# A change to a kernel

A Trainium2 kernel in raw Bass. Each change is traced through the code before it is run; then its result is given, and at the end why.

## The inputs

From the reference program:

~~~python
D_MODEL = 1024
BATCH = 1
SEQ = 1024
DEPTH = 2
DEC_BATCH = 8
DEC_SEQ = 4
PAST_LEN = 2048
PAGE_SIZE = 128
HEAD_DIM = 128
SB_HEADS = 12
BRANCH_WIDTH = 1536
MEM_HEADS = 4
MEM_WIDTH = 512
MIX_WIDTH = 2048
MEM_LEN = 256
POOL_WINDOWS = (2, 4, 8, 16)
POOL_GROUPS = 4
POOL_GROUP_WIDTH = 384
POOL_STATE_LEN = 15
POOL_IN_WIDTH = 4096
SB_IN_WIDTH = 7168
SB_BIAS_INIT = -7.0
Q_BLOCK = 128
RMS_EPS = 1e-6
N_POOL_LAYERS = (DEPTH + 1) // 2
N_SB_LAYERS = DEPTH // 2
kernel_name = "hybrid_pool_stickbreak_memory_decode_step"
_drawn_inputs = setup_inputs
def setup_inputs(seed: int = 0) -> dict:
    key = jax.random.key(seed)
    ks = jax.random.split(key, 21)
    f32 = jnp.float32
    n_pages = PAST_LEN // PAGE_SIZE
    n_used = DEC_BATCH * n_pages
    n_phys = n_used + n_used // 4
    def nrm(k, shape, scale=1.0):
        return jax.random.normal(k, shape, f32) * scale
    page_table = jax.random.permutation(ks[7], n_phys)[:n_used].reshape(DEC_BATCH, n_pages).astype(jnp.int32)
    return {
        "x_prompt": nrm(ks[0], (BATCH, SEQ, D_MODEL)),
        "x_sample": nrm(ks[1], (DEC_BATCH, DEC_SEQ, D_MODEL)),
        "cache_mem_k": nrm(ks[2], (DEPTH, DEC_BATCH, MEM_LEN, MEM_HEADS, HEAD_DIM)),
        "cache_mem_v": nrm(ks[3], (DEPTH, DEC_BATCH, MEM_LEN, MEM_HEADS, HEAD_DIM)),
        "state_pool": nrm(ks[4], (N_POOL_LAYERS, DEC_BATCH, POOL_STATE_LEN, BRANCH_WIDTH)),
        "cache_sb_k": nrm(ks[5], (N_SB_LAYERS, n_phys, PAGE_SIZE, SB_HEADS, HEAD_DIM)),
        "cache_sb_v": nrm(ks[6], (N_SB_LAYERS, n_phys, PAGE_SIZE, SB_HEADS, HEAD_DIM)),
        "page_table": page_table,
        "mem_prompt": nrm(ks[8], (BATCH, MEM_LEN, D_MODEL)),
        "norm_g": 1.0 + nrm(ks[9], (DEPTH, D_MODEL), 0.05),
        "w_in_pool": nrm(ks[10], (N_POOL_LAYERS, D_MODEL, POOL_IN_WIDTH), D_MODEL ** -0.5),
        "w_pool_grp": nrm(ks[11], (N_POOL_LAYERS, POOL_GROUPS, POOL_GROUP_WIDTH, POOL_GROUP_WIDTH), POOL_GROUP_WIDTH ** -0.5),
        "pool_scale": 1.0 + nrm(ks[12], (N_POOL_LAYERS, BRANCH_WIDTH), 0.05),
        "w_in_sb": nrm(ks[13], (N_SB_LAYERS, D_MODEL, SB_IN_WIDTH), D_MODEL ** -0.5),
        "sb_bias": SB_BIAS_INIT + nrm(ks[19], (N_SB_LAYERS, SB_HEADS), 0.3),
        "mem_norm_g": 1.0 + nrm(ks[14], (DEPTH, D_MODEL), 0.05),
        "w_mem_kv": nrm(ks[15], (DEPTH, D_MODEL, 2 * MEM_WIDTH), D_MODEL ** -0.5),
        "mem_q_g": 1.0 + nrm(ks[16], (DEPTH, HEAD_DIM), 0.05),
        "mem_k_g": 1.0 + nrm(ks[17], (DEPTH, HEAD_DIM), 0.05),
        "w_out": nrm(ks[18], (DEPTH, MIX_WIDTH, D_MODEL), MIX_WIDTH ** -0.5),
    }
def setup_inputs(seed=0):
    import zlib
    import numpy as np
    out = dict(_drawn_inputs(seed))
    spreads = {}
    factors = {'cache_sb_k': 3.065, 'pool_scale': 2.769, 'sb_bias': 8.0, 'mem_q_g': 8.0}
    for name, (base, spread) in spreads.items():
        noise = np.random.default_rng([zlib.crc32(name.encode()), seed]).standard_normal(out[name].shape)
        drawn = base * np.exp(spread * noise) if base else spread * noise
        out[name] = __import__('jax').numpy.asarray(drawn.astype(out[name].dtype))
    for name, factor in factors.items():
        out[name] = (out[name] * factor).astype(out[name].dtype)
    return out
~~~

## The kernel

This version passes the check below. Parts that the changes do not touch are left out, as marked.

~~~python
from contextlib import ExitStack
import concourse.bass as bass
from concourse import mybir
F32 = mybir.dt.float32
F32R = mybir.dt.float32r
I32 = mybir.dt.int32
ALU = mybir.AluOpType
ACT = mybir.ActivationFunctionType
AX_X = mybir.AxisListType.X
P = 128
D = 1024
KD = D // P
SEQ = 1024
NB_S, T_S = 8, 4
SAMPLES = NB_S * T_S
# ... lines 16 to 18 left out
TILES = SEQ // P
# ... lines 20 to 22 left out
MH = 4
# ... lines 24 to 36 left out
class Kit:
# ... lines 38 to 45 left out
    def sem(self, name):
        handle = self.nc.alloc_semaphore(name=self.tag + name)
        self.sems.append(handle)
        return handle
# ... lines 50 to 60 left out
def high_ahead(act, c, n, cols):
    act.wait_ge(c["ahead_loaded"], 16 * (n + 1))
    act.activation(c["w_hi"][:, :, 0:cols], c["w"][:, :, 0:cols], ACT.Copy).then_inc(c["ahead_hi"], 1)
# ... lines 64 to 67 left out
def setup_phase(nc, c, A):
    with ExitStack() as ctx:
# ... lines 70 to 75 left out
        bank = k.ps("bank", 2)
        loaded, made, turned, kept, steps = (k.sem(n) for n in ("loaded", "made", "turned", "kept", "steps"))
# ... lines 78 to 113 left out
                pe.transpose(bank[0][:, 0:NV], rows[0:NV, :], c["ident"][0:NV, 0:NV])
                pe.matmul(bank[1][:, 0:2 * HD + HEADS], c["ones"][0:1, :], row0[:, :], start=True,
                          stop=True).then_inc(turned, 1)
            @block.vector
            def _(dve):
                dve.wait_ge(steps, 3)
                dve.tensor_copy(posf[:, :], pos[:, :]).then_inc(kept, 1)
                dve.wait_ge(kept, 1)
                dve.reciprocal(rec[:, :], posf[:, :]).then_inc(kept, 1)
                dve.wait_ge(kept, 2)
                for g, w in enumerate(WINDOWS):
                    dve.tensor_scalar(c["short"][:, g, :], rec[:, :], float(w), 1.0, ALU.mult, ALU.max).then_inc(kept, 1)
                dve.wait_ge(turned, 1)
                dve.tensor_copy(c["vec"][:, :], bank[0][:, 0:NV]).then_inc(kept, 1)
                dve.tensor_copy(c["rowb"][:, :], bank[1][:, 0:2 * HD + HEADS]).then_inc(kept, 1)
                dve.wait_ge(made, 5)
                dve.tensor_scalar(c["neg_new"][:, :], c["keep_new"][:, :], 1.0, -NEG, ALU.subtract,
                                  ALU.mult).then_inc(kept, 1)
def norm_phase(nc, c, A, hT_hi, hT_lo, source, i):
    with ExitStack() as ctx:
        k = Kit(nc, ctx, f"n{i}_")
        grow = k.sb("grow", [P, D])
        x = k.sb("x", [P, TILES + 1, D])
        xn = k.sb("xn", [P, 2, D])
        junk = k.sb("junk", [P, D])
        ss = k.sb("ss", [P, 4 * (TILES + 1)])
        bank = k.ps("bank", 4)
        loaded = [k.sem(f"loaded{i}") for i in range(TILES + 1)]
        squared, mean, root, inv, normed, turned, hi, lo = (
            k.sem(n) for n in ("squared", "mean", "root", "inv", "normed", "turned", "hi", "lo"))
        gained = k.sem("gained")
        four = lambda t: t.rearrange("p (k m) -> p k m", k=4)
        N = TILES + 1
        col = lambda what, t: ss[:, what * N + t:what * N + t + 1]
        tok = lambda t: t * P if t < TILES else LAST
        with nc.Block() as block:
            @block.sync
            def _(sp):
                for t in range(N):
                    if t == 4:
                        load_ahead(sp, c, 0, A["w_in_sb"][0][:, 0:KU])
                    if t == 1:
                        sp.dma_start(grow[:, :], A["norm_g"][i].partition_broadcast(P)).then_inc(gained, 16)
                    pieces = source(t)
                    for r0, r1, src in pieces:
                        sp.dma_start(x[r0:r1, t, :], src).then_inc(loaded[t], 32 // len(pieces))
            @block.scalar
            def _(act):
                def evacuate(t):
                    for q in range(2):
                        act.wait_ge(turned, 2 * t + q + 1)
                        if t == N - 1 and q == 0:
                            act.wait_ge(lo, 2 * t)
                        act.activation(hT_hi[:, 4 * q:4 * q + 4, tok(t):tok(t) + P], four(bank[2 * (t % 2) + q][:, :]),
                                       ACT.Copy).then_inc(hi, 1)
                for t in range(N):
                    act.wait_ge(loaded[t], 32)
                    if t >= 1:
                        act.wait_ge(squared, t)
                    act.activation(junk[:, :], x[:, t, :], ACT.Square, accum_out=col(0, t)).then_inc(squared, 1)
                    act.wait_ge(mean, t + 1)
                    act.activation(col(2, t), col(1, t), ACT.Sqrt).then_inc(root, 1)
                    if t >= 1:
                        evacuate(t - 1)
                    if t == 3:
                        high_ahead(act, c, 0, KU)
                evacuate(N - 1)
            @block.vector
            def _(dve):
                def rest(t):
                    for q in range(2):
                        dve.wait_ge(hi, 2 * t + q + 1)
                        dve.tensor_tensor(hT_lo[:, 4 * q:4 * q + 4, tok(t):tok(t) + P], four(bank[2 * (t % 2) + q][:, :]),
                                          hT_hi[:, 4 * q:4 * q + 4, tok(t):tok(t) + P].bitcast(F32),
                                          ALU.subtract).then_inc(lo, 1)
                for t in range(N):
                    dve.wait_ge(squared, t + 1)
                    dve.tensor_scalar(col(1, t), col(0, t), 1.0 / D, EPS, ALU.mult, ALU.add).then_inc(mean, 1)
                    dve.wait_ge(root, t + 1)
                    dve.reciprocal(col(3, t), col(2, t)).then_inc(inv, 1)
                    dve.wait_ge(inv, t + 1)
                    if t >= 2:
                        dve.wait_ge(turned, 2 * t - 2)
                    if t == 0:
                        dve.wait_ge(gained, 16)
                    dve.scalar_tensor_tensor(out=xn[:, t % 2, :], in0=x[:, t, :], scalar=col(3, t), in1=grow[:, :],
                                             op0=ALU.mult, op1=ALU.mult).then_inc(normed, 1)
                    if t >= 1:
                        rest(t - 1)
                    if t == 3:
                        low_ahead(dve, c, 0, KU)
                rest(N - 1)
# ... lines 206 to 216 left out
def front_phase(nc, c, A, O, S, hT_hi, hT_lo, source):
    with ExitStack() as ctx:
# ... lines 219 to 224 left out
        ss = k.sb("ss", [P, 4 * (TILES + 1)])
# ... lines 226 to 237 left out
        bank = k.ps("bank", 4)
        mb = k.ps("mb", 2)
        kb = k.ps("kb", 2)
        xl = [k.sem(f"xl{n}") for n in range(NX)]
        wl = [k.sem(f"wl{n}") for n in range(2)]
        s = {n: k.sem(n) for n in (
            "gl squared mean root inv normed turned hi lo ml msq mmean mroot minv mnormed mturned mkept whi wlo thi tlo "
            "made ksq kmean kroot kinv kout kturned ktev vout stored").split()}
        N = TILES + 1
        col = lambda what, t: ss[:, what * N + t:what * N + t + 1]
        tok = lambda t: t * P if t < TILES else LAST
        four = lambda t: t.rearrange("p (k m) -> p k m", k=4)
        after = {1: [("A", 0)], 2: [("W", 0)], 3: [("W", 1), ("T", 0)], 4: [("P", 0), ("W", 2), ("P", 1)],
                 5: [("K", 0), ("P", 2), ("W", 3)], 6: [("P", 3), ("W", 4), ("V", 0)],
                 7: [("W", 5), ("T", 1), ("P", 4), ("P", 5), ("W", 6)],
                 8: [("K", 1), ("P", 6), ("W", 7), ("X", 0), ("P", 7), ("V", 1)]}
        with nc.Block() as block:
# ... lines 255 to 305 left out
            def _(act):
                def evacuate(t):
                    for q in range(2):
# ... lines 309 to 311 left out
                        act.activation(hT_hi[:, 4 * q:4 * q + 4, tok(t):tok(t) + P], four(bank[2 * (t % 2) + q][:, :]),
                                       ACT.Copy).then_inc(s["hi"], 1)
# ... lines 314 to 320 left out
                def weights(q):
# ... lines 322 to 324 left out
                    act.activation(w_hi[q % 2][:, :, :], w[q % 2][:, :, :], ACT.Copy).then_inc(s["whi"], 1)
# ... lines 326 to 345 left out
                def values(i):
                    if i:
                        act.wait_ge(s["stored"], 5 * 16)
                    for j in range(MJ):
                        act.wait_ge(s["made"], 8 * i + 7 + j)
                        act.activation(mv[:, j, :], mb[j][:, :], ACT.Copy).then_inc(s["vout"], 1)
# ... lines 352 to 497 left out
def pool_phase(nc, c, A, O, S, hT_hi, hT_lo):
    with ExitStack() as ctx:
# ... lines 500 to 514 left out
        bank = k.ps("bank", 6)
        aux = k.ps("aux", 2)
        wl = [k.sem(f"wl{i}") for i in range(2)]
        names = ("whi wlo wgl uready uevac stl zeroed sturned pooled mixed mready sums tailt tailc stored "
                 "ystored carried").split()
        s = {n: k.sem(n) for n in names}
# ... lines 521 to 531 left out
        with nc.Block() as block:
# ... lines 533 to 559 left out
            def _(act):
                def part(j):
# ... lines 562 to 564 left out
                    act.activation(w_hi[j % 2][:, :, :], w[j % 2][:, :, :], ACT.Copy).then_inc(s["whi"], 1)
                part(1)
                act.wait_ge(s["zeroed"], 1)
                for g in range(GROUPS):
# ... lines 569 to 571 left out
                    for m in range(GB):
                        for n in range(NT):
# ... lines 574 to 576 left out
                            ins = act.activation(up[:, m, HIST + n * TT:HIST + n * TT + cols], b[:, 0:cols], ACT.Copy)
                            if n == NT - 1:
                                act.activation(un[:, m, :], b[:, cols:TT], ACT.Copy)
                                ins = act.activation(us[:, m, :, HIST:SX], b[:, cols:TT].rearrange(
                                    "p (b t) -> p b t", t=T_S), ACT.Copy)
# ... lines 582 to 706 left out
def memory_attention_phase(nc, c, A, O, S, yT, i, w_src, q0, g0, hT_hi, hT_lo, hctx, following):
    with ExitStack() as ctx:
# ... lines 709 to 715 left out
        BL, BG = 4, NB_S // 4
        CT = BG * MH * T_S
        qpad = k.sb("qpad", [P, NB_S, MH, CT])
        sqs = k.sb("sqs", [P, R])
        mk = c["w"][:, :, :].rearrange("p k n -> p (k n)").rearrange("p (b j n) -> p b j n", b=3, j=MJ)
        NC = TILES * MH + 1
        bank = k.ps("bank", 8)
        wl = [k.sem(f"wl{n}") for n in range(2)]
        kl = [k.sem(f"kl{n}") for n in range(3)]
        names = "ktr own whi wlo ready evac squares padded sqready".split()
        s = {n: k.sem(n) for n in names}
# ... lines 727 to 730 left out
        with ExitStack() as wctx:
# ... lines 732 to 767 left out
            def _(act):
                def part(j):
# ... lines 770 to 772 left out
                    act.activation(w_hi[j % 2][:, :, :], w[j % 2][:, :, :], ACT.Copy).then_inc(s["whi"], 1)
                part(1)
                for blk in range(2 * MH):
                    for n in range(NT):
                        act.wait_ge(s["ready"], 3 * blk + n + 1)
                        src = bank[(blk % 2) * 3 + n][:, 0:TT]
                        if blk < MH:
                            ins = act.activation(qT[:, blk, unit(n)], src, ACT.Copy)
# ... lines 781 to 822 left out
        vl = [k.sem(f"vl{n}") for n in range(BL)]
        names = ("msq mean root inv rs kev ksc score mxs nbs ex rec nrm nrmP "
                 "kevD tr ptA ptD pv ym smx snb sex srec snrm str_ spt spv sve sel sym stored").split()
        s.update({n: k.sem(n) for n in names})
        def turned_probs(act, t):
# ... lines 828 to 830 left out
            act.activation(pT[:, 0:2, :, :], bank[4][:, :].rearrange("p (h j q) -> p h j q", h=2, j=MJ),
                           ACT.Copy).then_inc(s["ptA"], 1)
        with nc.Block() as block:
            @block.sync
            def _(sp):
# ... lines 836 to 849 left out
                sp.wait_ge(s["ym"], TILES - 1)
# ... lines 851 to 853 left out
                sp.wait_ge(s["ym"], TILES)
# ... lines 855 to 857 left out
            def _(act):
                act.wait_ge(s["mean"], 1)
                act.activation(st[:, 1, :], st[:, 0, :], ACT.Sqrt).then_inc(s["root"], 1)
                for b in range(NB_S):
# ... lines 862 to 864 left out
                    act.activation(mkT[:, b % BL, 2:4, :], bank[(5, 1)[b % 2]][:, :].rearrange("p (h m) -> p h m", h=2), ACT.Identity,
                                   scale=c["vec"][:, 44 + i:45 + i]).then_inc(s["kev"], 1)
# ... lines 867 to 879 left out
                for t in range(TILES):
                    turned_probs(act, t)
                    if t + 2 < TILES:
                        exponentials(t + 2)
                    if t == 1:
                        act.wait_ge(s["str_"], 1)
                        act.activation(psT[:, :, :], bank[7][:, MEM:2 * MEM].rearrange("p (j r) -> p j r", j=MJ),
                                       ACT.Copy).then_inc(s["spt"], 1)
                    if t in (3, 5):
                        g = (t - 3) // 2
                        act.wait_ge(s["spv"], g + 1)
                        act.activation(vev[:, g, :], bank[7][:, :], ACT.Copy).then_inc(s["sve"], 1)
                    following.high(act, t)
            @block.vector
            def _(dve):
# ... lines 895 to 943 left out
                for t in range(TILES):
# ... lines 945 to 949 left out
                    if t + 1 < TILES:
                        weights(t + 1)
                    if t + 2 < TILES:
                        maxima(t + 2)
                    if t == TILES - 1:
# ... lines 955 to 960 left out
            def _(gp):
                for t in range(TILES):
# ... lines 963 to 967 left out
            def _(pe):
                pe.wait_ge(s["sqready"], BG * MH)
                for t in range(TILES):
# ... lines 971 to 977 left out
                def turn_keys(b):
                    pe.wait_ge(kl[b % 3], 16 * (b // 3 + 1))
                    if b >= 2:
                        pe.wait_ge(s["kev"], b - 1)
# ... lines 982 to 989 left out
                def sample_scores(g):
                    pe.wait_ge(s["kev"], BL * (g + 1))
                    pe.wait_ge(s["kevD"], BL * (g + 1))
                    for h in range(MH):
                        for l in range(BL):
                            ins = pe.matmul(bank[7][l * CT:(l + 1) * CT, 0:MEM], qpad[:, g * BL + l, h, :], mkT[:, l, h, :],
# ... lines 996 to 1014 left out
                def sample_values(g):
# ... lines 1016 to 1020 left out
                    for j in range(MJ):
                        for l in range(BL):
                            ins = pe.matmul(bank[7][l * CT:(l + 1) * CT, :], psT[:, j, l * CT:(l + 1) * CT], mv[:, l, j, :],
# ... lines 1024 to 1035 left out
                pe.wait_ge(s["kev"], NB_S)
# ... lines 1037 to 1039 left out
                for t in range(TILES):
# ... lines 1041 to 1049 left out
                    else:
                        pe.wait_ge(s["kev"], NB_S)
# ... lines 1052 to 1058 left out
                    if t + 2 < TILES:
# ... lines 1060 to 1069 left out
                    if t == TILES - 2:
# ... lines 1071 to 1082 left out
class OutAhead:
    def __init__(self, nc, ctx, c, A, S, i, arena):
        self.k, self.c, self.A, self.S, self.i, self.arena = Kit(nc, ctx, f"of{i}_", "right"), c, A, S, i, arena
        self.order = list(range(KM)) if i == 0 else list(range(10)) + [12, 13, 14, 15, 10, 11]
        self.early, self.late = [([(0, 4), (4, 8), (8, 12)], (12, 16)), ([(0, 5), (5, 10), (12, 16)], (10, 12))][i]
    def allocate(self):
# ... lines 1089 to 1097 left out
        self.wl = [k.sem(f"wl{n}") for n in range(RAW)]
        self.samples = arena.samples
        self.whi, self.wlo, self.yl, self.yhi, self.ylo, self.sl, self.gated = (
            k.sem(n) for n in ("whi", "wlo", "yl", "yhi", "ylo", "sl", "gated"))
# ... lines 1102 to 1119 left out
        if n < SPLIT:
            self.weights(sp, n)
        elif n < SPLIT + len(self.early):
            self.rows(sp, self.early[n - SPLIT], self.yl)
            if n == SPLIT:
                self.sample_rows(sp, HEADS, KM)
        else:
            for at in range(SPLIT, RAW):
                self.weights(sp, at)
    def high(self, act, t):
        n = t - 2
        if 0 <= n < SPLIT:
            act.wait_ge(self.wl[n], 16)
            act.activation(self.w_hi[n][:, :], self.w[n], ACT.Copy).then_inc(self.whi, 1)
        if SPLIT <= n < SPLIT + len(self.early):
            act.wait_ge(self.yl, 16 * len(self.early))
            a, b = self.early[n - SPLIT]
            act.activation(self.y_hi[:, a:b, :], self.y[:, a:b, :], ACT.Copy).then_inc(self.yhi, 1)
    def low(self, dve, t):
        n = t - 2
        if 0 <= n < SPLIT:
            dve.wait_ge(self.whi, n + 1)
            dve.tensor_tensor(self.w_lo[n][:, :], self.w[n], self.w_hi[n][:, :].bitcast(F32), ALU.subtract
                              ).then_inc(self.wlo, 1)
        if SPLIT <= n < SPLIT + len(self.early):
            dve.wait_ge(self.yhi, n - SPLIT + 1)
            a, b = self.early[n - SPLIT]
            dve.tensor_tensor(self.y_lo[:, a:b, :], self.y[:, a:b, :], self.y_hi[:, a:b, :].bitcast(F32), ALU.subtract
                              ).then_inc(self.ylo, 1)
def out_phase(nc, c, A, yT, i, source, target, sample_in, sample_out, begun):
    with ExitStack() as ctx:
        k = Kit(nc, ctx, f"o{i}_")
        w, wl, y = begun.w, begun.wl, begun.y
        w_hi = begun.w_hi + [k.sb(f"w_hi{n}", [P, D], F32R) for n in range(SPLIT, KM)]
        w_lo = begun.w_lo + [k.sb(f"w_lo{n}", [P, D], F32R) for n in range(SPLIT, KM)]
        y_hi = [begun.y_hi, k.sb("y_hi1", [P, KM, P], F32R)]
        y_lo = [begun.y_lo, k.sb("y_lo1", [P, KM, P], F32R)]
        x = k.sb("x", [P, 2, D])
        CT = P // SAMPLES
        DC = D // CT
        xs = k.sb("xs", [P, DC])
        bank = k.ps("bank", 4)
        sbank = k.ps("sbank")
        xl = [k.sem(f"xl{n}") for n in range(2)]
        ol = [k.sem(f"ol{n}") for n in range(2)]
        s = {n: k.sem(n) for n in "yl yhi ylo ready added xsl made sadded stored".split()}
        N = TILES
        tok = lambda t: t * P
        part_of = lambda t: slice(0, KM) if t else slice(*begun.late)
        with nc.Block() as block:
            @block.sync
            def _(sp):
                def load_x(t):
                    if t >= 2:
                        sp.wait_ge(ol[t % 2], 16 * (t // 2))
                    sp.dma_start(x[:, t % 2, :], source(t)).then_inc(xl[t % 2], 16)
                def load_y(t):
                    sp.wait_ge(s["ylo"], t)
                    sp.dma_start(y[:, :, :], yT[:, :, tok(t):tok(t) + P].rearrange("k p t -> p k t")).then_inc(s["yl"], 16)
                    load_x(t)
                begun.rows(sp, begun.late, s["yl"])
                if i == 0:
                    begun.sample_rows(sp, HEADS, KM)
                for at in range(RAW, KM):
                    sp.wait_ge(begun.wlo, at - RAW + 1)
                    sp.wait_ge(s["made"], at - RAW + 1)
                    begun.weights(sp, at)
                    if at == 2 * RAW:
                        load_y(1)
                load_x(0)
                for m in range(CT):
                    sp.dma_start(xs[m * SAMPLES:(m + 1) * SAMPLES, :], sample_in[:, m * DC:(m + 1) * DC]
                                 ).then_inc(s["xsl"], 16)
                for t in range(N):
                    sp.wait_ge(s["added"], 2 * t + 2)
                    sp.dma_start(target(t), x[:, t % 2, :]).then_inc(ol[t % 2], 16)
                    if t + 2 < N:
                        load_y(t + 2)
                    if t == 1:
                        sp.wait_ge(s["sadded"], 1)
                        for m in range(CT):
                            sp.dma_start(sample_out[:, m * DC:(m + 1) * DC], xs[m * SAMPLES:(m + 1) * SAMPLES, :]
                                         ).then_inc(s["stored"], 16)
                sp.wait_ge(s["stored"], 16 * CT)
                for n in range(2):
                    sp.wait_ge(ol[n], 16 * ((N - n + 1) // 2))
            @block.scalar
            def _(act):
                def part(t):
                    act.wait_ge(s["yl"], 16 * (t + 1))
                    if t >= 2:
                        act.wait_ge(s["ready"], 2 * (t - 1))
                    r = part_of(t)
                    act.activation(y_hi[t % 2][:, r, :], y[:, r, :], ACT.Copy).then_inc(s["yhi"], 1)
                for at in range(SPLIT, KM):
                    if at == RAW:
                        part(0)
                    if at == KM - 3:
                        part(1)
                    act.wait_ge(wl[at % RAW], 16 * (at // RAW + 1))
                    act.activation(w_hi[at][:, :], w[at % RAW], ACT.Copy).then_inc(begun.whi, 1)
                for t in range(2, N):
                    part(t)
            @block.vector
            def _(dve):
                def rest(t):
                    dve.wait_ge(s["yhi"], t + 1)
                    r = part_of(t)
                    dve.tensor_tensor(y_lo[t % 2][:, r, :], y[:, r, :], y_hi[t % 2][:, r, :].bitcast(F32),
                                      ALU.subtract).then_inc(s["ylo"], 1)
                for at in range(SPLIT, KM):
                    if at == RAW:
                        rest(0)
                    if at == KM - 3:
                        rest(1)
                    dve.wait_ge(begun.whi, at + 1)
                    dve.tensor_tensor(w_lo[at][:, :], w[at % RAW], w_hi[at][:, :].bitcast(F32), ALU.subtract
                                      ).then_inc(begun.wlo, 1)
                for t in range(N):
                    if t and t + 1 < N:
                        rest(t + 1)
                    if t == 1:
                        dve.wait_ge(s["xsl"], 16 * CT)
                        dve.wait_ge(s["made"], KM)
                        dve.tensor_tensor(xs[:, :], sbank[:, 0:DC], xs[:, :], ALU.add).then_inc(s["sadded"], 1)
                    dve.wait_ge(xl[t % 2], 16 * (t // 2 + 1))
                    for half in range(2):
                        dve.wait_ge(s["ready"], 2 * t + half + 1)
                        a = x[:, t % 2, half * 512:(half + 1) * 512]
                        dve.tensor_tensor(a, bank[2 * (t % 2) + half][:, :], a, ALU.add).then_inc(s["added"], 1)
            @block.tensor
            def _(pe):
                def sample_product(at):
# ... lines 1253 to 1260 left out
                    for m in range(CT):
# ... lines 1262 to 1285 left out
def in_phase(nc, c, A, O, S, hT_hi, hT_lo):
    with ExitStack() as ctx:
# ... lines 1288 to 1292 left out
        krows = k.sb("krows", [P, 2, TILES, P])
# ... lines 1294 to 1296 left out
        CT = P // SAMPLES
        VC = KU // CT
        hs = k.sb("hs", [P, KD, SAMPLES])
        vs = k.sb("vs", [P, 4, VC])
        bank = k.ps("bank", 6)
        aux = k.ps("aux", 2)
        wl = [k.sem(f"wl{n}") for n in range(2)]
        sl = [k.sem(f"sl{n}") for n in range(2)]
        kl = [k.sem(f"kl{n}") for n in range(2)]
        vl = [k.sem(f"vl{n}") for n in range(VR)]
        s = {n: k.sem(n) for n in "whi wlo ready evac turned rowed vready vevac whole smade sevac sstored".split()}
# ... lines 1308 to 1314 left out
        N = TILES
# ... lines 1316 to 1326 left out
        with nc.Block() as block:
# ... lines 1328 to 1350 left out
            def _(gp):
                for u in range(VU):
# ... lines 1353 to 1357 left out
                    if t == 2:
                        gp.wait_ge(s["sevac"], j + 1)
                        dst = O["sbv_s"][0].rearrange("b t h d -> (b t) (h d)")
                        for m in range(CT):
                            gp.dma_start(dst[:, j * KU + m * VC:j * KU + (m + 1) * VC],
                                         vs[m * SAMPLES:(m + 1) * SAMPLES, j, :]).then_inc(s["sstored"], 16)
                gp.wait_ge(s["sstored"], 16 * 4 * CT)
# ... lines 1365 to 1370 left out
            def _(act):
                def part(j):
# ... lines 1373 to 1377 left out
                    act.activation(w_hi[j % 2][:, :, :], w[j % 2][:, :, :], ACT.Copy).then_inc(s["whi"], 1)
                part(1)
                for b, (kind, h) in enumerate(blocks):
                    for n in range(NT):
# ... lines 1382 to 1386 left out
                        act.activation(stage[:, b % 2, unit(n)], bank[(b % 2) * 3 + n][:, 0:TT],
                                       ACT.Silu if kind == "gate" else ACT.Copy).then_inc(s["evac"], 1)
# ... lines 1389 to 1432 left out
            def _(pe):
# ... lines 1434 to 1460 left out
                for u in range(VU):
                    j, t = 12 + u // N, u % N
                    if t == 0:
# ... lines 1464 to 1466 left out
                        for kk in range(KD):
                            for m in range(CT):
# ... lines 1469 to 1479 left out
HH = HEADS // 2
# ... lines 1481 to 1486 left out
class StickAhead:
    def __init__(self, nc, ctx, c, A, O, S, arena, out):
        self.arena, self.out = arena, out
        self.k, self.c, self.A, self.O, self.S = Kit(nc, ctx, "bf_", "right"), c, A, O, S
    def allocate(self):
# ... lines 1492 to 1502 left out
        self.kl = [k.sem(f"kl{n}") for n in range(NK)]
        self.vl = [k.sem(f"vl{n}") for n in range(NV)]
        self.paged, self.scored, self.rest, self.queried, self.added = (
            k.sem(n) for n in ("paged", "scored", "rest", "queried", "added"))
    def allocate_rest(self, k):
        self.vpage += [k.sb(f"vpage{n}", [P, BW]) for n in range(NV - 2, NV)]
        self.gh = k.sb("gh", [P, 2, SEQ])
        self.vh = k.sb("vh", [P, 2, TILES, HD])
# ... lines 1511 to 1527 left out
        A, S = self.A, self.S
# ... lines 1529 to 1540 left out
        O, S = self.O, self.S
# ... lines 1542 to 1551 left out
def stick_phase(nc, c, A, O, S, begun):
    Q = P // PG
    QW = PG * T_S
    GC = HEADS * QW
    BC = 2 * GC
    UR = HH * QW
    CT = 32
    QP = PG * CT + QW
    TP = 8
    VT, VM = P // CT, HEADS // (P // CT)
# ... lines 1562 to 1618 left out
    with ExitStack() as ctx:
# ... lines 1620 to 1637 left out
        kev = k.sb("kev", [UR, 4, P])
# ... lines 1639 to 1651 left out
        krow = k.ps("krow")
        vout = k.ps("vout")
        s = {n: k.sem(n) for n in (
            "sph spo tris zero biased qb zr zev nab ee el spr tri tsub ax pvd oev ktr kr rev kdone dzev dnab dee dl dspr "
            "rs rr dc dt dax vdone ve sel so nz nzev nx ne nln nm nsr nt na nout gsl").split()}
        kl, vl = begun.kl, begun.vl
        hl = [k.sem(f"hl{n}") for n in range(2)]
        gl = [k.sem(f"gl{n}") for n in range(2)]
        wl = [k.sem(f"wl{n}") for n in range(2)]
        ys = [k.sem(f"ys{n}") for n in range(2)]
# ... lines 1662 to 1668 left out
        with nc.Block() as block:
# ... lines 1670 to 1697 left out
            def _(gp):
# ... lines 1699 to 1721 left out
                def queries(i):
                    if i >= 2:
                        gp.wait_ge(s["kr"], 8 * (i - 1))
                    for half in range(2):
                        place = qd[:, i % 2, half * HH * QP:(half + 1) * HH * QP].rearrange("p (h w) -> p h w", w=QP)
                        place = place[:, :, 0:PG * CT].rearrange("p h (f c) -> p h f c", c=CT)
# ... lines 1728 to 1769 left out
                    gp.dma_start(S["yT1"][h, :, 0:SEQ], gh[:, h % 2, :]).then_inc(ys[h % 2], 16)
                for n in range(2):
                    gp.wait_ge(ys[n], 16 * HEADS // 2)
            @block.scalar
            def _(act):
                def evacuate(t):
                    h, ch, kb, q0, n, diag, first, last = steps[t]
                    act.wait_ge(s["zr"], t + 1)
                    if t >= 3:
                        act.wait_ge(s["tsub"], t - 2)
                    if t >= 2:
                        act.wait_ge(s["spr"], t - 1)
                    bias_h = c["rowb"][:, 2 * HD + h:2 * HD + h + 1]
                    act.activation(soft[:, t % 2, 0:n], zbank[t % 2][:, 0:n], ACT.Abs, bias=bias_h, scale=SCALE
                                   ).then_inc(s["nab"], 1)
                    act.activation(z[:, t % 3, 0:n], zbank[t % 2][:, 0:n], ACT.Identity, bias=bias_h, scale=SCALE
                                   ).then_inc(s["zev"], 1)
                def log_part(t):
                    n = steps[t][4]
                    act.wait_ge(s["nab"], t + 1)
                    act.activation(soft[:, t % 2, 0:n], soft[:, t % 2, 0:n], ACT.Exp, scale=-1.0).then_inc(s["ee"], 1)
                    act.wait_ge(s["ee"], t + 1)
                    act.activation(soft[:, t % 2, 0:n], soft[:, t % 2, 0:n], ACT.Ln, bias=1.0).then_inc(s["el"], 1)
                def step(t):
                    if t + 2 < NSTEP:
                        log_part(t + 2)
                    n = steps[t][4]
                    act.wait_ge(s["tsub"], t + 1)
                    act.activation(a[:, t % 3, 0:n], a[:, t % 3, 0:n], ACT.Exp).then_inc(s["ax"], 1)
                    if t + 2 < NSTEP:
                        high(t + 2)
                    if t + 3 < NSTEP:
                        evacuate(t + 3)
                def high(t):
                    n = steps[t][4]
                    act.wait_ge(s["spr"], t + 1)
                    if t >= 3:
                        act.wait_ge(s["tri"], t - 1)
                    act.activation(spl_hi[:, t % 3, 0:n], spl[:, 0:n], ACT.Copy).then_inc(s["sph"], 1)
                def rows_out(u):
                    act.wait_ge(s["kr"], u + 1)
                    if u >= 4:
                        act.wait_ge(s["kdone"], u - 3)
                    act.activation(kev[:, u % 4, :], krow[0:UR, 0:P], ACT.Copy).then_inc(s["rev"], 1)
                def softplus(b):
                    act.wait_ge(s["dnab"], b + 1)
                    act.activation(dx[:, :], dx[:, :], ACT.Exp).then_inc(s["dee"], 1)
                    act.wait_ge(s["dee"], b + 1)
                    act.activation(dx[:, :], dx[:, :], ACT.Ln, bias=1.0).then_inc(s["dl"], 1)
                def weights(b):
                    act.wait_ge(s["dt"], b + 1)
                    if b >= 2:
                        act.wait_ge(s["vdone"], 8 * (b - 1))
                    for i in range(2):
                        g = 3 - 2 * (b % 2) - i
                        place = daw[:, :, :].rearrange("p x c -> p (x c)")[:, PG * g * VR:PG * (g + 1) * VR]
                        place = place.rearrange("p (y c) -> p y c", c=CT)[:, :, 0:VM * TP]
                        act.activation(place.rearrange("p y (m t) -> p y m t", t=TP)[:, :, :, 0:T_S],
                                       dz[:, b % 2, (g % 2) * GC:(g % 2 + 1) * GC].rearrange(
                                           "p (m y t) -> p y m t", m=VM, t=T_S), ACT.Exp).then_inc(s["dax"], 1)
                def values_out(i):
                    act.wait_ge(s["vdone"], PAGES * (i + 1))
                    if i:
                        act.wait_ge(s["sel"], i)
                    act.activation(vev[:, :], vout[:, 0:VC], ACT.Copy).then_inc(s["ve"], 1)
                act.preload_act_table_set("natural_log_exp_and_others")
                evacuate(0)
                evacuate(1)
                log_part(0)
                log_part(1)
                high(0)
                high(1)
                evacuate(2)
                for e in order:
                    if e[0] == "P":
                        step(e[1])
                    if e[0] == "O" and e[1] >= 3:
                        act.wait_ge(s["kr"], NU)
                        out.high(act, e[1] - 1)
                    if e == ("N", 0):
                        act.wait_ge(s["nx"], 1)
                        act.activation(xn[:, :, :], xn[:, :, :], ACT.Exp).then_inc(s["ne"], 1)
                        act.wait_ge(s["ne"], 1)
                        act.activation(xn[:, :, :], xn[:, :, :], ACT.Ln, bias=1.0).then_inc(s["nln"], 1)
                    if e == ("N", 2):
                        act.wait_ge(s["nt"], 1 + HEADS)
                        act.activation(an[:, :, :], an[:, :, :], ACT.Exp).then_inc(s["na"], 1)
# ... lines 1857 to 2028 left out
            def _(pe):
# ... lines 2030 to 2036 left out
                                    start=True, stop=not diag, skip_group_check=True)
                    if diag:
                        if t == 0:
                            pe.wait_ge(s["tris"], 2)
                        ins = pe.matmul(zbank[t % 2][:, 0:P], ident_r[:, :], neg_r[:, :], start=False, stop=True,
                                        skip_group_check=True)
                    ins.then_inc(s["zr"], 1)
                def values(t):
                    h, ch, kb, q0, n, diag, first, last = steps[t]
                    pe.wait_ge(s["ax"], t + 1)
                    if first and 2 * h + ch:
                        pe.wait_ge(s["oev"], 2 * h + ch)
                    if first and ch == 0:
                        pe.wait_ge(wl[h % 2] if h else begun.rest, 16 * ((h + 1) // 2) if h else 32)
                    pe.matmul(obank[:, 512 - n:512], vh[:, h % 2, kb, :], a[:, t % 3, 0:n], start=first, stop=last,
                              skip_group_check=True).then_inc(s["pvd"], 1)
                def step(t):
                    if t + 3 < NSTEP:
                        scores(t + 3)
                    if t:
                        pe.wait_ge(s["tsub"], t)
                    n, first, last = steps[t][4], steps[t][6], steps[t][7]
                    if t and not steps[t - 1][7]:
                        m = steps[t - 1][4]
                        pe.matmul(cbank[:, 512 - m:512], before_r[:, :], spl_hi[:, (t - 1) % 3, 0:m], start=False,
                                  stop=False, skip_group_check=True)
                        pe.matmul(cbank[:, 512 - m:512], before_r[:, :], spl_lo[:, (t - 1) % 3, 0:m], start=False,
                                  stop=False, skip_group_check=True)
                    if t == 0:
                        pe.wait_ge(s["tris"], 4)
                    pe.wait_ge(s["sph"], t + 1)
                    pe.matmul(cbank[:, 512 - n:512], suffix_r[:, :], spl_hi[:, t % 3, 0:n], start=first, stop=False,
                              skip_group_check=True)
                    pe.wait_ge(s["spo"], t + 1)
                    pe.matmul(cbank[:, 512 - n:512], suffix_r[:, :], spl_lo[:, t % 3, 0:n], start=False, stop=False,
                              skip_group_check=True).then_inc(s["tri"], 1)
                    if t:
                        values(t - 1)
                def unit(u, odd):
                    i, half = u // 8, u % 2
                    if odd == 0:
                        pe.wait_ge(s["ktr"], PG * (u + 1))
                        pe.wait_ge(s["qb"], 2 * PG * i + PG * (half + 1))
                        if u:
                            pe.wait_ge(s["rev"], u)
                    for f in range(PG):
                        for pair in range(HH // 2):
                            h = 2 * pair + odd
                            at = (half * HH + h) * QP - odd * QW + f * CT
                            ins = pe.matmul(krow[pair * CT:(pair + 1) * CT, 0:P],
                                            qd[:, i % 2, at:at + CT], kt[u % 2][:, h, f, :],
                                            start=odd == 0 and f == 0, stop=odd == 1 and f == PG - 1)
                    if odd:
                        ins.then_inc(s["kr"], 1)
                def turned(u):
                    b = u // 4
                    g, half = group(u)
                    pe.wait_ge(s["rev"], u + 1)
                    if u % 4 == 0:
                        if b >= 2:
                            pe.wait_ge(s["dt"], b - 1)
                        elif b == 1:
                            pe.wait_ge(s["nt"], 1)
                    place = sbank[b % 2][:, (g % 2) * GC:(g % 2 + 1) * GC].rearrange(
                        "p (m x n t) -> p n m x t", m=VM, x=PG, n=VT)[:, half * VT // 2:(half + 1) * VT // 2]
                    pick = c["ident"][0:UR, 0:UR].rearrange("p (n m c t) -> p n m c t", m=VM, c=P // Q, t=T_S)
                    for x in range(PG):
                        for cc in range(P // Q):
                            ins = pe.matmul(place[cc * Q:(cc + 1) * Q, :, :, x, :], kev[:, u % 4, x * Q:(x + 1) * Q],
                                            pick[:, :, :, cc, :], start=True, stop=True)
                    ins.then_inc(s["kdone"], 1)
                def sums(b):
                    pe.wait_ge(s["dzev"], b + 1)
                    pe.wait_ge(s["dspr"], b + 1)
                    pe.matmul(sbank[b % 2][:, 0:BC], c["suffix"][:, :], dsp[:, b % 2, :], start=True, stop=False)
                    pe.wait_ge(s["rr"], b + 1)
                    pe.matmul(sbank[b % 2][:, 0:BC], c["ones"][:, :], dr[:, b % 2, :], start=False, stop=True
                              ).then_inc(s["dc"], 1)
                def page(n):
                    i, at = value_page(n)
                    pe.wait_ge(vl[n % NV], 16 * (n // NV + 1))
                    if n % 4 == 0:
                        pe.wait_ge(s["dax"], n // 4 + 1)
                    if n == 0:
                        pe.wait_ge(s["nout"], 1)
                    elif n % PAGES == 0:
                        pe.wait_ge(s["so"], i)
                    for m in range(VT):
                        ins = pe.matmul(vout[m * CT:(m + 1) * CT, 0:VC], daw[:, at, m * CT:(m + 1) * CT],
                                        vpage[n % NV][:, m * VC:(m + 1) * VC], start=n % PAGES == 0,
                                        stop=n % PAGES == PAGES - 1)
                    ins.then_inc(s["vdone"], 1)
                def select(i):
# ... lines 2130 to 2140 left out
                            ins = pe.matmul(sbank[1][0:SAMPLES, h * SAMPLES:(h + 1) * SAMPLES], kn[:, h, :], qn[:, h, :],
                                            start=True, stop=True)
                        ins.then_inc(s["nz"], 1)
                    if m == 2:
                        pe.wait_ge(s["nm"], 1 + HEADS)
                        pe.matmul(sbank[1][0:SAMPLES, 0:NC_], c["suffix"][0:SAMPLES, 0:SAMPLES],
                                  nsp[0:SAMPLES, :, :].rearrange("p h t -> p (h t)"), start=True, stop=True
                                  ).then_inc(s["nz"], 1)
                    if m == 3:
                        pe.wait_ge(s["na"], 1)
                        for h in range(HEADS):
                            ins = pe.matmul(vout[:, h * SAMPLES:(h + 1) * SAMPLES], vn[:, h * HD:(h + 1) * HD], an[:, h, :],
                                            start=True, stop=True)
                        ins.then_inc(s["nz"], 1)
                for t in range(3):
                    scores(t)
                for e in order:
                    if e[0] == "P":
                        step(e[1])
                    if e[0] == "K":
                        unit(e[1], e[2])
                    if e[0] == "T":
                        turned(e[1])
                    if e[0] == "C":
                        sums(e[1])
                    if e[0] == "V":
                        page(e[1])
                    if e[0] == "S":
                        select(e[1])
                    if e[0] == "N":
                        new_tokens(e[1])
                    if e == ("P", NSTEP - 1):
                        values(NSTEP - 1)
def program(nc, A, O):
    S = {n: nc.dram_tensor(f"scratch_{n}", shape, F32, kind="Internal").ap() for n, shape in (
        ("yT0", (16, P, T)), ("yT1", (16, P, T)), ("x1", (T, D)), ("qT", (HEADS, P, T)), ("kT", (HEADS, P, T)),
        ("gT", (HEADS, P, T)), ("mkT", (2, P, MH * MEM)))}
    with ExitStack() as ctx:
        k = Kit(nc, ctx, "c_")
        c = {"ident": k.sb("ident", [P, P]), "ones": k.sb("ones", [P, P]), "suffix": k.sb("suffix", [P, P]),
             "before": k.sb("before", [P, P]), "neg": k.sb("neg", [P, P]),
             "keep_new": k.sb("keep_new", [SAMPLES, SAMPLES]), "neg_new": k.sb("neg_new", [SAMPLES, SAMPLES]),
             "short": k.sb("short", [P, GROUPS, 16]), "vec": k.sb("vec", [P, 46]),
             "rowb": k.sb("rowb", [P, 2 * HD + HEADS])}
        setup_phase(nc, c, A)
        def x_rows(t):
            if t < TILES:
                return [(0, P, A["x_prompt"][0, t * P:(t + 1) * P, :])]
            return [(0, P - SAMPLES, A["x_prompt"][0, LAST:SEQ, :]),
                    (P - SAMPLES, P, A["x_sample"].rearrange("b t d -> (b t) d"))]
        def x1_rows(t):
            return [(0, P, S["x1"][t * P:(t + 1) * P, :])] if t < TILES else [(0, P, S["x1"][LAST:T, :])]
        flat = lambda a: a.rearrange("b t d -> (b t) d")
        tile = lambda t: slice(t * P, (t + 1) * P)
        ends = ((lambda t: A["x_prompt"][0, tile(t), :], lambda t: S["x1"][tile(t), :], flat(A["x_sample"]), S["x1"][SEQ:T, :]),
                (lambda t: S["x1"][tile(t), :], lambda t: O["y_prompt"][0, tile(t), :], S["x1"][SEQ:T, :], flat(O["y_sample"])))
        for i in range(2):
            with ExitStack() as lctx:
                c["w"] = Kit(nc, lctx, f"l{i}_", "right").sb("w", [P, KD, KU])
                arena = Arena(nc, lctx, c, i)
                out = OutAhead(nc, lctx, c, A, S, i, arena)
                sctx = lctx.enter_context(ExitStack())
                with ExitStack() as hctx:
                    kh = Kit(nc, hctx, f"h{i}_", "right")
                    hT_hi = kh.sb("hT_hi", [P, KD, T], F32R)
                    hT_lo = kh.sb("hT_lo", [P, KD, T], F32R)
                    c["w_hi"], c["w_lo"] = (kh.sb(n, [P, KD, KU], F32R) for n in ("w_hi", "w_lo"))
                    c["ahead_loaded"], c["ahead_hi"], c["ahead_lo"] = (
                        kh.sem(n) for n in ("ahead_loaded", "ahead_hi", "ahead_lo"))
                    if i == 0:
                        front_phase(nc, c, A, O, S, hT_hi, hT_lo, x_rows)
                        pool_phase(nc, c, A, O, {"yT": S["yT0"]}, hT_hi, hT_lo)
                        w_in, q0, following = A["w_in_pool"][0], 2 * BW, out
                    else:
                        norm_phase(nc, c, A, hT_hi, hT_lo, x1_rows, i)
                        in_phase(nc, c, A, O, S, hT_hi, hT_lo)
                        w_in, q0, following = A["w_in_sb"][0], 4 * BW, StickAhead(nc, sctx, c, A, O, S, arena, out)
                    with ExitStack() as mctx:
                        km = Kit(nc, mctx, f"mem{i}_")
                        c["mkT"], c["mv"] = km.sb("mkT", [P, MH, MEM]), km.sb("mv", [P, MJ, MW])
                        memory_attention_phase(nc, c, A, O, S, S[f"yT{i}"], i, w_in, q0, q0 + MW, hT_hi, hT_lo, hctx,
                                               following)
                if i:
                    stick_phase(nc, c, A, O, S, following)
                sctx.close()
                out_phase(nc, c, A, S[f"yT{i}"], i, *ends[i], out)
_INS = ["x_prompt", "x_sample", "cache_mem_k", "cache_mem_v", "state_pool", "cache_sb_k", "cache_sb_v", "page_table",
# ... lines 2228 to 2250 left out
~~~

## The check

Each version is built for the chip and then run in the instruction-level simulator with its race detector on. The run must end, and the outputs must be finite and agree with the reference within bounds. A version can fail by a data race, a semaphore race, a deadlock, NaN or inf, wrong values, a read of memory that it has not written, or a refusal by the build. The simulator fills memory that was never written with NaN and refuses most reads of bytes that still belong to an earlier tile.

## Change 1, to the kernel above

~~~diff
--- before.py
+++ after.py
@@ -1810,7 +1810,7 @@
                     act.wait_ge(s["kr"], u + 1)
                     if u >= 4:
                         act.wait_ge(s["kdone"], u - 3)
-                    act.activation(kev[:, u % 4, :], krow[0:UR, 0:P], ACT.Copy).then_inc(s["rev"], 1)
+                    act.activation(kev[:, u % 4, :], krow[0:UR, u % 2 * P:(u % 2 + 1) * P], ACT.Copy).then_inc(s["rev"], 1)
                 def softplus(b):
                     act.wait_ge(s["dnab"], b + 1)
                     act.activation(dx[:, :], dx[:, :], ACT.Exp).then_inc(s["dee"], 1)
@@ -2077,13 +2077,13 @@
                     if odd == 0:
                         pe.wait_ge(s["ktr"], PG * (u + 1))
                         pe.wait_ge(s["qb"], 2 * PG * i + PG * (half + 1))
-                        if u:
-                            pe.wait_ge(s["rev"], u)
+                        if u >= 2:
+                            pe.wait_ge(s["rev"], u - 1)
                     for f in range(PG):
                         for pair in range(HH // 2):
                             h = 2 * pair + odd
                             at = (half * HH + h) * QP - odd * QW + f * CT
-                            ins = pe.matmul(krow[pair * CT:(pair + 1) * CT, 0:P],
+                            ins = pe.matmul(krow[pair * CT:(pair + 1) * CT, u % 2 * P:(u % 2 + 1) * P],
                                             qd[:, i % 2, at:at + CT], kt[u % 2][:, h, f, :],
                                             start=odd == 0 and f == 0, stop=odd == 1 and f == PG - 1)
                     if odd:
~~~

### Trace

1. Diff, in order.
 - Hunk 1, `rows_out(u)` on ScalarE: the source moves from `krow[0:UR, 0:P]` to columns `u % 2 * P` to `(u % 2 + 1) * P`. Destination `kev[:, u % 4, :]` and semaphores `kr`, `kdone`, `rev` are unchanged.
 - Hunk 2, `unit(u, odd)` on TensorE: `if u: wait_ge(rev, u)` becomes `if u >= 2: wait_ge(rev, u - 1)`.
 - Hunk 3: the matmul output moves to the same column half of `krow`.

2. Shapes. The reshape of `qd` and `kt[u % 2][:, h, f, :]` indicate PG = 4, with T_S = 4: QW = 16, HH = 6, UR = 96. The three pairs write partitions 0-31, 32-63 and 64-95. Even u uses columns 0-127 and odd u columns 128-255, bytes 0-511 and 512-1023 per partition. `krow = k.ps("krow")` is a single PSUM tile; the `ps` helper is left out, but `bank[7][:, :]` evacuated into 512-wide values and `sbank[b % 2][:, 0:BC]` with BC = 384 fit a full 2 KiB bank. Both halves fit and both lie in one bank. Operands stay fp32 and legal for both engines.

3. Do the halves agree? u = 0 writes 0:128 and is read at 0:128; u = 1 uses 128:256 on both sides; u = 63, if reached, uses 128:256. The last `unit(u, 1)` matmul raises `kr`, and `rows_out(u)` waits for `kr >= u + 1`. Right bytes are read.

4. Does `start` in one half harm the other? `start=odd == 0 and f == 0` clears written-bits for the whole bank in each written quadrant. At unit u's start, unit u - 1 has issued all its matmuls, and TensorE matmuls complete in program order. Clearing changes bits, not data, so the unread result of u - 1 survives. Within unit u, the f = 0, odd = 0 matmul is the only start per quadrant, so its sum stays intact too.

5. Does the weaker wait protect a half from being overwritten? u = 2 waits `rev >= 1`, so `rows_out(0)` has read half 0. u = 3 waits `rev >= 2`, covering `rows_out(1)`. A middle trip, u = 20, waits `rev >= 19`, covering `rows_out(18)`. No byte-level overwrite occurs. `kt[u % 2]` still has `ktr` before its read, and `kev` still has `kdone >= u - 3`.

6. Does anything keep TensorE off the bank while ScalarE reads it? For u = 1 there is now no `rev` wait. `rows_out(0)` becomes ready at `kr = 1` and reads columns 0:128, partitions 0-95. `unit(1, 0)` needs `ktr >= 8` and its `qb` count, then writes columns 128:256 in the same quadrants. For u = 2, `rev >= 1` says nothing of `rows_out(1)`. The Trainium skill's PSUM page says a TensorE write and ScalarE read in the same bank and quadrant collide even at disjoint columns. The old `rev >= u` wait separated exactly this pair.

7. Could another wait order the pair indirectly? `turned(u)` waits `rev >= u + 1`, but its position in `order` is left out. `P` steps may also lie between units. TensorE `step(t + 1)` waits for `sph >= t + 2`, raised by ScalarE `high(t + 1)` inside its `step(t - 1)`, and `values(t)` waits for `ax >= t + 1`, raised in ScalarE `step(t)`. Thus one P between `("K", u - 1, 1)` and `("K", u, 0)` proves ScalarE only through the exponential of the preceding step, which can precede `rows_out(u - 1)`. Two P steps could prove more.

8. How dense are the units? A causal prompt with 512-wide chunks gives 4 + 8 = 12 steps per head, 144 over 12 heads. Eight units per sample over eight samples give 64 units, 128 K events with two `odd` parts. That is nearly one K event per P step, so if the two kinds alternate, two P steps do not separate most neighbouring units. The exact `order` is hidden, but an indirect edge for every one of 63 pairs is unlikely unless each `turned(u - 1)` precedes `unit(u, 0)`.

9. Weighing. Values, group flags, kev slots and progress hold: a weaker wait adds no cycle. The exposed fault is TensorE writing one half of `krow` while ScalarE evacuates the other half of the same bank and quadrants. It is possible from u = 1 onward, with hidden event placement as the only remaining protection. The forecast is a PSUM bank conflict reported as a data race.

Verdict before the run: it fails with a data race (chance of passing: 14 in 100).

### Result

The version failed with a data race.

~~~text
PsumBankConflict: PSUM bank conflict (core 0): Activation READ(b_krow0) and the earlier PE WRITE(b_krow0) both use PSUM bank 6, partitions 0-31, and nothing orders them: the earlier instruction is PE instruction #8707 and engine Activation is only synchronized with PE instructions through #8690.
Prior Instruction I-22013 :  PE Matmult out=[dt.float32@b_krow0_set+128:[[512, 32], [1, 128]]] in=[dt.float32@ar1_arena_set+9600:[[12288, 128], [1, 128]], dt.float32@b_qd_set+960:[[3456, 128], [1, 32]]] start_tensor_calc=False stop_tensor_calc=False tile_size=(128, 32) tile_position=(0, 0) 
Current Instruction I-17366 : ACT Activation wait:S[b_kr]>=1 out=[dt.float32@b_kev_set:[[512, 96], [1, 128]]] in=[dt.float32@b_krow0_set:[[512, 96], [1, 128]], 0, 1, 0] func=ActivationFunctionType.Copy  update:S[b_rev]++1
~~~

## Why change 1 failed

Another version passed the same check. Against the failing version (the hunks that bear on the fault; 4 others are left out):

~~~diff
--- before.py
+++ after.py
@@ -1810,7 +1816,7 @@
                     act.wait_ge(s["kr"], u + 1)
                     if u >= 4:
                         act.wait_ge(s["kdone"], u - 3)
-                    act.activation(kev[:, u % 4, :], krow[0:UR, u % 2 * P:(u % 2 + 1) * P], ACT.Copy).then_inc(s["rev"], 1)
+                    act.activation(kev[:, u % 4, :], krow[0:UR, 0:P], ACT.Copy).then_inc(s["rev"], 1)
                 def softplus(b):
                     act.wait_ge(s["dnab"], b + 1)
                     act.activation(dx[:, :], dx[:, :], ACT.Exp).then_inc(s["dee"], 1)
@@ -2077,13 +2083,13 @@
                     if odd == 0:
                         pe.wait_ge(s["ktr"], PG * (u + 1))
                         pe.wait_ge(s["qb"], 2 * PG * i + PG * (half + 1))
-                        if u >= 2:
-                            pe.wait_ge(s["rev"], u - 1)
+                        if u:
+                            pe.wait_ge(s["rev"], u)
                     for f in range(PG):
                         for pair in range(HH // 2):
                             h = 2 * pair + odd
                             at = (half * HH + h) * QP - odd * QW + f * CT
-                            ins = pe.matmul(krow[pair * CT:(pair + 1) * CT, u % 2 * P:(u % 2 + 1) * P],
+                            ins = pe.matmul(krow[pair * CT:(pair + 1) * CT, 0:P],
                                             qd[:, i % 2, at:at + CT], kt[u % 2][:, h, f, :],
                                             start=odd == 0 and f == 0, stop=odd == 1 and f == PG - 1)
                     if odd:
~~~

The cause is the weakened wait `if u >= 2: pe.wait_ge(s["rev"], u - 1)`. Alternating 128 columns of `krow` separates the bytes but not the bank: both halves fit in one 2 KiB bank.

For u = 1, `unit(1, 0)` waits for no `rev`. The message's write is at `b_krow0_set+128`, with `b_qd_set+960`. For i = 0, half = 1, 6 * 144 = 864, and the remaining 96 is f = 3 with h = 0. The write is therefore the tenth of the twelve matmuls of `unit(1, 0)`. The Activation waiting `S[b_kr]>=1` and reading offset 0 is `rows_out(0)`. It is synchronized with PE only through #8690, while the write is #8707. In the simulator that write came before the read, and nothing orders the two.

The deciding rule is the one in the message and the Trainium skill's PSUM page: two engines in one bank and quadrant need an order, even at disjoint columns. The repair's `if u:` with `pe.wait_ge(s["rev"], u)` cures it, because `rows_out(u - 1)` has finished before unit u writes. Returning both sides to `0:P` keeps the layouts matched, but it is the wait that supplies the order.

A chip would be exposed too. If the accesses overlap there, the PSUM page gives `PSUM_COLLISION`, with wrong data possible in the read. Not run on a chip.

The trace in hindsight. The forecast was right. Step 6 decided it, by naming `rows_out(0)` against `unit(1, 0)` in disjoint columns of one bank. The result settles the doubt in steps 7 and 8 for that pair: no indirect edge orders it.

Step 1 is false in "Hunk 3: the matmul output moves": the printed diff has two hunks, and that line is in the second.

Recounted and standing: UR = 6 * 16 = 96, BC = 384, 144 steps, 64 units, and `rev >= 19` at u = 20.

Steps 7 and 8 rest on the left-out `order`. "is unlikely unless each" in step 8 was a guess about its placement, and the other pairs stay unsettled. The one-bank size in step 2 leaned on the left-out `ps` helper.

To carry over. When a single PSUM buffer is split into column halves and its reuse wait is relaxed by one trip, check whether both halves share a bank and quadrant. If they do, the writing engine still needs an ordering against the other engine's read of the opposite half.
